# A change to a kernel

A Trainium2 kernel in raw Bass. Each change is traced through the code before it is run; then its result is given, and at the end why.

## The inputs

From the reference program:

~~~python
D_MODEL = 1024
BATCH = 1
SEQ = 1024
DEPTH = 1
D_MIX = 1024
HEAD_DIM = 64
BLOCK = 128
A_HEADS = 8
A_KV_HEADS = 2
A_REP = A_HEADS // A_KV_HEADS
A_WIDTH = A_HEADS * HEAD_DIM
WINDOW = 128
B_HEADS = 8
B_NOPE = 64
B_ROPE = 32
B_V = 64
B_WIDTH = B_HEADS * B_V
Q_LORA = 384
KV_LORA = 256
ROPE_BASE = 10000.0
EPS = 1e-6
IN_SIZES = (
    A_WIDTH,
    A_KV_HEADS * HEAD_DIM,
    A_KV_HEADS * HEAD_DIM,
    A_WIDTH,
    Q_LORA,
    KV_LORA,
    B_ROPE,
    B_WIDTH,
)
IN_COLS = int(sum(IN_SIZES))
kernel_name = "hymba_swa_sink_alibi_mla_encoder"
_drawn_inputs = setup_inputs
def setup_inputs(seed: int = 0) -> dict:
    key = jax.random.key(seed)
    ks = jax.random.split(key, 12)
    f32 = jnp.float32
    x = jax.random.normal(ks[0], (BATCH, SEQ, D_MODEL), f32)
    norm_mix = 1.0 + 0.01 * jax.random.normal(ks[1], (DEPTH, D_MODEL), f32)
    w_in = jax.random.normal(ks[2], (DEPTH, D_MODEL, IN_COLS), f32) * D_MODEL ** -0.5
    attn_sink = 0.5 * jax.random.normal(ks[3], (DEPTH, A_HEADS), f32)
    q_a_norm = 1.0 + 0.01 * jax.random.normal(ks[4], (DEPTH, Q_LORA), f32)
    w_uq = jax.random.normal(ks[5], (DEPTH, Q_LORA, B_HEADS * (B_NOPE + B_ROPE)), f32) * Q_LORA ** -0.5
    kv_a_norm = 1.0 + 0.01 * jax.random.normal(ks[6], (DEPTH, KV_LORA), f32)
    w_ukv = jax.random.normal(ks[7], (DEPTH, KV_LORA, B_HEADS * (B_NOPE + B_V)), f32) * KV_LORA ** -0.5
    w_out = jax.random.normal(ks[8], (DEPTH, D_MIX, D_MODEL), f32) * D_MIX ** -0.5
    final_norm = 1.0 + 0.01 * jax.random.normal(ks[9], (D_MODEL,), f32)
    return {"x": x, "norm_mix": norm_mix, "w_in": w_in, "attn_sink": attn_sink,
            "q_a_norm": q_a_norm, "w_uq": w_uq, "kv_a_norm": kv_a_norm, "w_ukv": w_ukv,
            "w_out": w_out, "final_norm": final_norm}
def setup_inputs(seed=0):
    import zlib
    import numpy as np
    out = dict(_drawn_inputs(seed))
    spreads = {}
    factors = {'norm_mix': 8.0, 'attn_sink': 8.0, 'q_a_norm': 8.0, 'kv_a_norm': 8.0, 'final_norm': 5.694}
    for name, (base, spread) in spreads.items():
        noise = np.random.default_rng([zlib.crc32(name.encode()), seed]).standard_normal(out[name].shape)
        drawn = base * np.exp(spread * noise) if base else spread * noise
        out[name] = __import__('jax').numpy.asarray(drawn.astype(out[name].dtype))
    for name, factor in factors.items():
        out[name] = (out[name] * factor).astype(out[name].dtype)
    return out
~~~

## The kernel

This version passes the check below. Parts that the changes do not touch are left out, as marked.

~~~python
from contextlib import ExitStack
import numpy as np
import concourse.bass as bass
from concourse import mybir
F32 = mybir.dt.float32
F32R = mybir.dt.float32r
ALU = mybir.AluOpType
ACT = mybir.ActivationFunctionType
AX = mybir.AxisListType
P = 128
SEQ = 1024
D = 1024
NT = SEQ // P
KT = D // P
HALF = 512
# ... lines 16 to 19 left out
ROPE = 32
HR = ROPE // 2
QK = HD + ROPE
QL = 384
KVL = 256
QLT = QL // P
KVLT = KVL // P
LT = QLT + KVLT
A_SCALE = HD ** -0.5
B_SCALE = QK ** -0.5
EPS = 1e-6
MASKED = 1e30
QA, KA, VA, GA, CQ = 0, 512, 640, 768, 1280
# ... lines 33 to 40 stand in the diff
def f(ap):
    return ap.bitcast(F32)
def encoder(nc, x, norm_mix, w_in, attn_sink, q_a_norm, w_uq, kv_a_norm, w_ukv, w_out, final_norm,
            rope_nat, rope_q, dist, out):
    q_scr = nc.dram_tensor("q_nope_scratch", [HEADS * HD, SEQ], F32, kind="Internal").ap()
    qr_scr = nc.dram_tensor("q_rope_scratch", [2, P, SEQ], F32, kind="Internal").ap()
    k_scr = nc.dram_tensor("k_nope_scratch", [HEADS * HD, SEQ], F32, kind="Internal").ap()
    kr_scr = nc.dram_tensor("k_rope_scratch", [ROPE, SEQ], F32, kind="Internal").ap()
    v_scr = nc.dram_tensor("v_scratch", [SEQ, HEADS * HD], F32, kind="Internal").ap()
    with ExitStack() as ctx:
        def sem(name):
            return ctx.enter_context(nc.semaphore(name))
        def at(name, kb, shape, dt=F32):
            return nc.alloc_sbuf_tensor_at(name, shape, dt, offset=BASE + int(kb * 1024))
        ident = at("ident", 0, [P, P])
        stat = at("stat", 0.5, [P, 96])
        sinkb = at("sinkb", 0.875, [P, HEADS])
        nsink = at("nsink", 0.90625, [P, HEADS])
        hT_hi = at("hT_hi", 1, [P, KT, SEQ], F32R)
        hT_lo = at("hT_lo", 33, [P, KT, SEQ], F32R)
        wn_hi = at("wn_hi", 65, [P, KT, NW], F32R)
        wn_lo = at("wn_lo", 90, [P, KT, NW], F32R)
        wn_raw = at("wn_raw", 115, [P, 3, NW])
        x_in = at("x_in", 124.5, [P, 2, D])
# ... lines 65 to 70 stand in the diff
        kr_t = at("kr_t", 154, [P, 4, NT, HR])
        r_nat = at("r_nat", 156, [P, 2, NT, HR])
        vA = at("vA", 157, [P, NT, GROUPS, P], F32R)
        latT_hi = at("latT_hi", 165, [P, LT, SEQ], F32R)
        latT_lo = at("latT_lo", 185, [P, LT, SEQ], F32R)
        uq_raw = at("uq_raw", 115, [P, QLT, HEADS, QK])
# ... lines 77 to 83 left out
        stage = at("stage", 89, [P, 4, HALF])
        r_tmp = at("r_tmp", 97, [P, 4, HALF])
# ... lines 86 to 90 left out
        w_raw = at("w_raw", 115, [P, 2, KT, P])
        w_hi = at("w_hi", 124.5, [P, 2, KT, P], F32R)
        w_lo = at("w_lo", 132.5, [P, 2, KT, P], F32R)
        distb = at("distb", 140.5, [P, 3 * P])
        p_w = at("p_w", 142, [P, 2, REP, 3 * P])
        ol_w = at("ol_w", 154, [HD, HALF])
        pT_wh = at("pT_wh", 197, [P, 2, HALF], F32R)
        pT_wl = at("pT_wl", 201, [P, 2, HALF], F32R)
        Y = at("Y", 165, [P, KT, SEQ])
        pT_hi = at("pT_hi", 1, [P, 2, NT, HALF], F32R)
        pT_lo = at("pT_lo", 33, [P, 2, NT, HALF], F32R)
# ... lines 102 to 106 left out
        ol_b = at("ol_b", 113, [HD, HALF])
# ... lines 108 to 111 left out
        wo_raw = at("wo_raw", 148.5, [P, 4, D])
        o_b = at("o_b", 197, [P, 2, HALF])
        OUT_KB = {"y_hi": (65, 73, 81, 5, 69, 37, 21, 53), "y_lo": (97, 101, 124.5, 9, 77, 41, 25, 57),
                  "wo_hi": (115, 105, 89, 13, 85, 45, 29, 61), "wo_lo": (119, 109, 1, 33, 93, 17, 49, 128.5)}
        y_hi, y_lo, wo_hi, wo_lo = ([at(f"{n}{k}", kb, [P, SEQ], F32R) for k, kb in enumerate(OUT_KB[n])]
                                    for n in ("y_hi", "y_lo", "wo_hi", "wo_lo"))
        x_r = at("x_r", 132.5, [P, 2, D])
        o_n = at("o_n", 140.5, [P, 2, D])
# ... lines 120 to 125 stand in the diff
            return stat[:, c:c + 4]
        nm_b, sum_b, r_b = stat[:, 40:44], stat[:, 44:48], stat[:, 32:36]
        ps = ctx.enter_context(nc.psum_tensor("ps", [P, 8, HALF], F32))
        s_id = sem("ident_ready")
        s_gmix, s_glat, s_rnat, s_rq, s_sink, s_dist, s_gfin = (
            sem(n) for n in ("g_mix_in", "g_lat_in", "rope_nat_in", "rope_q_in", "sink_in", "dist_in",
                             "g_fin_in"))
        s_x = [sem(f"x_in{i}") for i in range(2)]
        s_wn = [sem(f"wn_in{i}") for i in range(3)]
        s_chain = sem("dve_chain")
# ... lines 136 to 141 stand in the diff
        s_lT, s_lhi, s_latT = sem("lat_transposed"), sem("latT_hi_ready"), sem("latT_ready")
        s_krr = sem("k_rope_ready")
        s_uqi, s_ukvi = sem("uq_in"), sem("ukv_in")
        s_uqh, s_uq, s_ukvh, s_ukv = sem("uq_hi_ready"), sem("uq_ready"), sem("ukv_hi_ready"), sem("ukv_ready")
        s_up, s_upa, s_upd = sem("up_done"), sem("up_copied_act"), sem("up_copied_dve")
        s_st = [sem(f"stage_stored{i}") for i in range(4)]
        s_w = [sem(f"w_in{i}") for i in range(2)]
        s_wh, s_wr = sem("w_hi_ready"), sem("w_ready")
        s_g, s_ga, s_ge = sem("gated_done"), sem("gated_act"), sem("gated_evacuated")
        s_ws, s_wm, s_wnm, s_we, s_wrd, s_wp = (sem(n) for n in (
            "w_scores", "w_max", "w_negmax", "w_exp", "w_recip", "w_probs_pool"))
        s_wpd = sem("w_probs_dve")
        s_wT, s_wTh, s_wTl, s_wpv, s_wol, s_wo, s_wy = (sem(n) for n in (
            "w_transposed", "w_pT_hi", "w_pT_lo", "w_pv", "w_o_lo", "w_o", "w_y"))
        s_h0, s_h0l = sem("head0_hi"), sem("head0_split")
        s_vr, s_krl, s_qki = sem("v_raw_in"), sem("k_rope_in"), sem("qk_raw_in")
        s_sph, s_sph2, s_sp, s_sp2 = sem("qk_hi_split"), sem("v_hi_split"), sem("qk_split"), sem("v_split")
        s_bs, s_bm, s_be, s_br, s_bp = (sem(n) for n in (
            "b_scores", "b_negmax", "b_exp", "b_recip", "b_probs"))
        s_bT, s_bTh, s_bTl, s_bpv, s_bol, s_bo, s_by = (sem(n) for n in (
            "b_transposed", "b_pT_hi", "b_pT_lo", "b_pv", "b_o_lo", "b_o", "b_y"))
        s_woi = [sem(f"wo_in{i}") for i in range(4)]
        s_yh, s_yl, s_woh, s_wol2 = sem("y_hi_ready"), sem("y_ready"), sem("wo_hi_ready"), sem("wo_ready")
        s_o01 = sem("first_tiles_split")
        s_xr = [sem(f"x_again{i}") for i in range(2)]
        s_op, s_oadd, s_oss, s_ogain, s_ovar, s_orms, s_orstd, s_on0, s_on1 = (sem(n) for n in (
            "out_projected", "out_added", "out_ssq", "out_gained", "out_var", "out_rms", "out_rstd", "out_half0",
            "out_half1"))
        s_out = [sem(f"out_stored{i}") for i in range(2)]
# ... lines 171 to 188 left out
        M_COLS = [KA] + [QA + P * i for i in range(4)] + [GA + P * i for i in range(4)] \
            + [GB + P * i for i in range(4)]
        NM = len(M_COLS)
        N_WIN_JOB = 2 * (NM - 5)
        def beside(s):
            if s == 0:
                return N_WIN_JOB, range(KT)
# ... lines 196 to 204 left out
        B_GROUPS = B_UNITS // 4
        def nat_banks(t):
            return 2 + 2 * (t % 3), 3 + 2 * (t % 3)
        block = ctx.enter_context(nc.Block())
        @block.sync
# ... lines 210 to 239 stand in the diff
            sp.dma_start(ukv_raw[:, :, :, :],
                         w_ukv.rearrange("(k p) (h c) -> p k h c", p=P, c=P)).then_inc(s_ukvi, 16)
            sp.dma_start(r_q[:, :, :], rope_q).then_inc(s_rq, 16)
            def load_w(m):
                if m >= 2:
# ... lines 245 to 252 left out
            for j, (kind, t, h) in enumerate(UP):
                wait_up_copied(sp, j)
                src, cols = stage[:, j % 4, :], slice(h * HALF, (h + 1) * HALF)
                if kind == "r":
                    dst = qr_scr[t, :, cols]
                elif kind == "q":
                    dst = q_scr[t * P:(t + 1) * P, cols]
                elif kind == "kr":
                    dst, src = kr_scr[:, cols], stage[0:ROPE, j % 4, :]
                elif kind == "k":
                    dst = k_scr[t * P:(t + 1) * P, cols]
# ... lines 264 to 266 left out
            sp.wait_ge(s_hT, 2 * NT)
# ... lines 268 to 298 left out
            sp.dma_start(g_fin[:, :], final_norm.partition_broadcast(P)).then_inc(s_gfin, 16)
# ... lines 300 to 310 left out
            for t in range(NT):
                for c in range(2):
                    sp.wait_ge((s_on0, s_on1)[c], t + 1)
                    cols = slice(c * HALF, (c + 1) * HALF)
                    sp.dma_start(out[t * P:(t + 1) * P, cols], o_n[:, t % 2, cols]).then_inc(s_out[t % 2], 16)
# ... lines 316 to 320 left out
        def _(pool):
            def split(raw, hi, lo, done_hi, n_hi, done):
                nc.gpsimd.tensor_scalar(hi, raw, 1.0, 1.0, ALU.mult, ALU.mult).then_inc(done_hi, 1)
                pool.wait_ge(done_hi, n_hi)
                last = nc.gpsimd.tensor_tensor(lo, raw, f(hi), ALU.subtract)
                if done is not None:
                    last.then_inc(done, 1)
                return last
            nc.gpsimd.memset(ident[:, :], 0.0).then_inc(s_id, 1)
            pool.wait_ge(s_id, 1)
# ... lines 331 to 338 stand in the diff
                for k in range(QLT):
                    for dst, c, w in ((slice(0, 4), 0, HD), (4, HD, HR), (5, HD + HR, HR)):
                        hi, lo = uq_hi[:, k, dst, :], uq_lo[:, k, dst, :]
                        if w == HD:
                            hi, lo = (a.rearrange("p a (b c) -> p (a b) c", c=w) for a in (hi, lo))
# ... lines 344 to 346 left out
                        if part == 0:
                            last = nc.gpsimd.tensor_scalar(hi, raw, 1.0, 1.0, ALU.mult, ALU.mult)
                        else:
                            last = nc.gpsimd.tensor_tensor(lo, raw, f(hi), ALU.subtract)
# ... lines 351 to 354 left out
            for part in range(2):
                for k in range(KVLT):
                    for hi, lo, c in ((uk_hi, uk_lo, 0), (uv_hi, uv_lo, HD)):
                        raw = ukv_raw[:, k, :, c:c + HD]
                        if part == 0:
                            last = nc.gpsimd.tensor_scalar(hi[:, k, :, :], raw, 1.0, 1.0, ALU.mult, ALU.mult)
                        else:
                            last = nc.gpsimd.tensor_tensor(lo[:, k, :, :], raw, f(hi[:, k, :, :]), ALU.subtract)
# ... lines 363 to 365 left out
            def split_w(m):
# ... lines 367 to 371 left out
                split(w_raw[:, m % 2, :, :], w_hi[:, m % 2, :, :], w_lo[:, m % 2, :, :], s_wh, m + 1, s_wr)
            def probs_w(u):
                pool.wait_ge(s_wrd, u + 1)
                w = len(w_keys(u)) * P
                for r in range(POOL_R):
                    nc.gpsimd.tensor_scalar(p_w[:, u % 2, r, 0:w], p_w[:, u % 2, r, 0:w], w_col(5, u)[:, r:r + 1],
                                            0.5, ALU.mult, ALU.mult).then_inc(s_wp, 1)
            def gate_w(u):
# ... lines 380 to 386 left out
                nc.gpsimd.tensor_tensor(y, y, o_w[:, u % 2, :, :], ALU.mult).then_inc(s_wy, 1)
            for m in range(NM - 3):
                split_w(m)
            for s in range(W_UNITS + 2):
                if s < W_UNITS:
                    probs_w(s)
                if s == W_UNITS:
                    pool.wait_ge(s_h0, 1)
                    nc.gpsimd.tensor_tensor(k_lo[:, 0, :], k_raw[:, :], f(k_hi[:, 0, :]),
                                            ALU.subtract).then_inc(s_h0l, 1)
# ... lines 397 to 400 left out
            def split_piece(h, i):
                hp = h % 2
                if i in (0, 3):
# ... lines 404 to 408 left out
                    nc.gpsimd.tensor_scalar(hi[:, hp, :], raw[:, :], 1.0, 1.0, ALU.mult,
                                            ALU.mult).then_inc(s_sph, 1)
                elif i < 6:
# ... lines 412 to 415 left out
                    last = nc.gpsimd.tensor_tensor(lo[:, hp, c], raw[:, c], f(hi[:, hp, c]), ALU.subtract)
                    if i in (2, 5):
                        last.then_inc(s_sp, 1)
                elif i == 7:
# ... lines 420 to 424 left out
                    split(raw, vB[:, hp, :, 0:HD], vB[:, hp, :, HD:P], s_sph2, h + 1, s_sp2)
            def probs_b(U):
                pool.wait_ge(s_br, U + 1)
                nc.gpsimd.tensor_scalar(p_b[:, (U + 1) % 4, :], p_b[:, (U + 1) % 4, :], r_b[:, U % 4:U % 4 + 1], 0.5,
                                        ALU.mult, ALU.mult).then_inc(s_bp, 1)
            def gate_b(j, c):
# ... lines 431 to 433 left out
                y = Y[:, 4 + j, c * HALF:(c + 1) * HALF]
                nc.gpsimd.tensor_tensor(y, y, o_b[:, c, :], ALU.mult).then_inc(s_by, 1)
            def wo_hi_k(k):
                pool.wait_ge(s_woi[k % 4], 16 * (k // 4 + 1))
                nc.gpsimd.tensor_scalar(wo_hi[k][:, :], wo_raw[:, k % 4, :], 1.0, 1.0, ALU.mult, ALU.mult) \
                    .then_inc(s_woh, 1)
            def first_piece(k, i):
                cols = slice((i + 1) % 2 * HALF, ((i + 1) % 2 + 1) * HALF)
# ... lines 442 to 445 left out
                elif i < 3:
                    pool.wait_ge(s_woh, k + 1)
                    nc.gpsimd.tensor_tensor(wo_lo[k][:, cols], wo_raw[:, k % 4, cols], f(wo_hi[k][:, cols]),
                                            ALU.subtract)
                else:
                    pool.wait_ge(s_yh, k + 1)
                    last = nc.gpsimd.tensor_tensor(y_lo[k][:, cols], Y[:, k, cols], f(y_hi[k][:, cols]),
                                                   ALU.subtract)
# ... lines 454 to 476 left out
        def _(act):
            def h_hi(t):
                for a in range(2):
                    act.wait_ge(s_xT, 2 * t + a + 1)
                    nc.scalar.activation(hT_hi[:, 4 * a:4 * a + 4, t * P:(t + 1) * P],
                                         ps[:, a, :].rearrange("p (k c) -> p k c", c=P),
# ... lines 483 to 501 stand in the diff
                                     ps[:, 0, :].rearrange("p (k c) -> p k c", c=P), ACT.Copy)
                nc.scalar.activation(latT_hi[:, 4, t * P:(t + 1) * P], ps[:, 1, 0:P],
                                     ACT.Copy).then_inc(s_lhi, 1)
            for t in range(NT):
# ... lines 506 to 520 stand in the diff
                nc.scalar.activation(lrms, lvar, ACT.Sqrt).then_inc(s_lrms, 1)
            lat_hi(NT - 2)
            lat_hi(NT - 1)
            for j, (kind, t, h) in enumerate(UP):
                if kind in BY_DVE:
                    continue
# ... lines 527 to 529 left out
                n = ROPE if kind == "kr" else P
                if kind == "q":
                    nc.scalar.activation(stage[:, j % 4, :], ps[:, UP_BANK[j % 8], :], ACT.Copy,
                                         scale=B_SCALE).then_inc(s_upa, 1)
                else:
                    nc.scalar.activation(stage[0:n, j % 4, :], ps[0:n, UP_BANK[j % 8], :],
                                         ACT.Copy).then_inc(s_upa, 1)
            def evac_g(g):
                m, cols, bank = g // 2, slice(g % 2 * HALF, (g % 2 + 1) * HALF), g_bank(g)
                act.wait_ge(s_g, g + 1)
                if m == 0:
                    wait_all_stored(act)
                    for q in range(GROUPS):
                        for half in (0, HD):
                            last = nc.scalar.activation(k_hi2[half:half + HD, q, cols],
                                                        ps[HD * q:HD * (q + 1), bank, :], ACT.Copy)
                elif m < 5:
                    for q in range(2):
                        h = 2 * (m - 1) + q
                        last = nc.scalar.activation(q_st[0:HD, h, cols], ps[HD * q:HD * (q + 1), bank, :],
                                                    ACT.Copy, scale=-A_SCALE / SLOPE[h])
                else:
                    last = nc.scalar.activation(Y[:, m - 5, cols], ps[:, bank, :], ACT.Tanh, scale=0.5)
                last.then_inc(s_ga, 1)
            def exp_w(u, r):
# ... lines 555 to 557 left out
                nc.scalar.activation(p, p, ACT.Exp, bias=w_col(0, u)[:, r:r + 1], scale=-1.0,
                                     accum_out=w_col(3, u)[:, r:r + 1])
# ... lines 560 to 562 left out
            def pT_w_hi(c):
# ... lines 564 to 566 left out
                nc.scalar.activation(pT_wh[:, c % 2, :], ps[:, 4 + c % 2, :], ACT.Copy).then_inc(s_wTh, 1)
            def o_w_lo(u):
# ... lines 569 to 571 left out
                nc.scalar.activation(ol_w[:, :], ps[HD:P, 7, :], ACT.Copy).then_inc(s_wol, 1)
            for g in range(N_WIN_JOB):
                evac_g(g)
            def head0_hi():
# ... lines 576 to 578 left out
                nc.scalar.activation(k_hi[:, 0, :], k_raw[:, :], ACT.Copy).then_inc(s_h0, 1)
                nc.scalar.activation(q_hi[:, 0, :], q_raw[:, :], ACT.Copy).then_inc(s_h0, 1)
# ... lines 581 to 602 left out
            def exp_b(U):
# ... lines 604 to 607 left out
                nc.scalar.activation(p_b[:, (U + 1) % 4, :], ps[:, b:b + 2, :].rearrange("p b c -> p (b c)"), ACT.Exp,
                                     bias=nm_b[:, U % 4:U % 4 + 1],
                                     accum_out=sum_b[:, U % 4:U % 4 + 1]).then_inc(s_be, 1)
            def pT_b_hi(U, a):
# ... lines 612 to 615 left out
                nc.scalar.activation(pT_hi[:, G % 2, 4 * a:4 * a + 4, U % 4 * P:(U % 4 + 1) * P],
                                     ps[:, 4 + a, :].rearrange("p (k c) -> p k c", c=P),
                                     ACT.Copy).then_inc(s_bTh, 1)
            def o_b_lo(G):
# ... lines 620 to 622 left out
                nc.scalar.activation(ol_b[:, :], ps[HD:P, 6 + G % 2, :], ACT.Copy).then_inc(s_bol, 1)
            def y_hi_part(k, c):
# ... lines 625 to 629 left out
                cols = slice(c * HALF, (c + 1) * HALF)
                last = nc.scalar.activation(y_hi[k][:, cols], Y[:, k, cols], ACT.Copy)
                if c == 1:
                    last.then_inc(s_yh, 1)
            for U in range(B_UNITS + 7):
                if U == 2:
                    act.wait_ge(s_vr, 16)
                    act.wait_ge(s_g, 2 * NM)
                    nc.scalar.activation(vB[:, 0, :, 0:HD], v_raw[:, :, 0:HD], ACT.Copy).then_inc(s_sph2, 1)
# ... lines 639 to 660 left out
            for t in range(NT):
                for c in range(2):
                    act.wait_ge(s_oadd, 2 * t + c + 1)
                    cols = slice(c * HALF, (c + 1) * HALF)
                    nc.scalar.activation(x_r[:, t % 2, cols], o_n[:, t % 2, cols], ACT.Square, scale=D ** -0.5,
                                         accum_out=oss[:, 2 * (t % 2) + c:2 * (t % 2) + c + 1]).then_inc(s_oss, 1)
                act.wait_ge(s_ovar, t + 1)
                nc.scalar.activation(rms[:, t:t + 1], var[:, t:t + 1], ACT.Sqrt).then_inc(s_orms, 1)
                act.wait_ge(s_ogain, t + 1)
                act.wait_ge(s_orstd, t + 1)
                nc.scalar.activation(o_n[:, t % 2, 0:HALF], o_n[:, t % 2, 0:HALF], ACT.Copy,
                                     scale=rstd[:, t:t + 1]).then_inc(s_on0, 1)
        @block.vector
        def _(dve):
            chain = [0]
            def link(ins):
                chain[0] += 1
                ins.then_inc(s_chain, 1)
                dve.wait_ge(s_chain, chain[0])
            def h_lo(t):
                for a in range(2):
                    dve.wait_ge(s_hhi, 2 * t + a + 1)
                    nc.vector.tensor_tensor(hT_lo[:, 4 * a:4 * a + 4, t * P:(t + 1) * P],
# ... lines 684 to 704 stand in the diff
                cols = slice(t * P, (t + 1) * P)
                nc.vector.tensor_tensor(latT_lo[:, 0:4, cols], ps[:, 0, :].rearrange("p (k c) -> p k c", c=P),
                                        f(latT_hi[:, 0:4, cols]), ALU.subtract)
                nc.vector.tensor_tensor(latT_lo[:, 4, cols], ps[:, 1, 0:P], f(latT_hi[:, 4, cols]),
                                        ALU.subtract).then_inc(s_latT, 1)
            dve.wait_ge(s_glat, 32)
            for t in range(NT):
                a, b = nat_banks(t)
                dve.wait_ge(s_va, t + 1)
                nc.vector.tensor_tensor(vA[:, t, :, HD:P], ps[:, a, 0:P].rearrange("p (g c) -> p g c", c=HD),
                                        f(vA[:, t, :, 0:HD]), ALU.subtract)
                dve.wait_ge(s_lss, t + 1)
                nc.vector.tensor_scalar(lvar[:, 0:1], lss[:, 0:1], 1.0 / QL, EPS, ALU.mult, ALU.add)
                nc.vector.tensor_scalar(lvar[:, 1:2], lss[:, 1:2], 1.0 / KVL, EPS, ALU.mult,
                                        ALU.add).then_inc(s_lvar, 1)
                if t >= 2:
# ... lines 721 to 730 stand in the diff
            lat_lo(NT - 1)
            dve.wait_ge(s_rnat, 16)
            x1, x2, cos, sin = kr_n[:, :, 0:HR], kr_n[:, :, HR:ROPE], r_nat[:, 0, :, :], r_nat[:, 1, :, :]
            for i, (a, b) in enumerate(((x1, cos), (x2, sin), (x1, sin), (x2, cos))):
                last = nc.vector.tensor_tensor(kr_t[:, i, :, :], a, b, ALU.mult)
            link(last)
            nc.vector.tensor_tensor(kr_r[:, :, 0:HR], kr_t[:, 0, :, :], kr_t[:, 1, :, :], ALU.subtract)
            nc.vector.tensor_tensor(kr_r[:, :, HR:ROPE], kr_t[:, 2, :, :], kr_t[:, 3, :, :],
                                    ALU.add).then_inc(s_krr, 1)
            dve.wait_ge(s_rq, 16)
            for j, (kind, t, h) in enumerate(UP):
                if kind == "r" and t == 1:
                    x1, x2 = ps[:, UP_BANK[(j - 1) % 8], :], ps[:, UP_BANK[j % 8], :]
                    cos, sin = (r_q[:, i, h * HALF:(h + 1) * HALF] for i in range(2))
# ... lines 745 to 749 left out
                    for i, (a, b) in enumerate(((x1, cos), (x2, sin), (x1, sin), (x2, cos))):
                        last = nc.vector.tensor_tensor(r_tmp[:, i, :], a, b, ALU.mult)
                    link(last)
                    nc.vector.tensor_tensor(stage[:, (j - 1) % 4, :], r_tmp[:, 0, :], r_tmp[:, 1, :],
                                            ALU.subtract)
                    nc.vector.tensor_tensor(stage[:, j % 4, :], r_tmp[:, 2, :], r_tmp[:, 3, :],
                                            ALU.add).then_inc(s_upd, 2)
# ... lines 757 to 760 left out
            def evac_g(g):
                m, cols, bank = g // 2, slice(g % 2 * HALF, (g % 2 + 1) * HALF), g_bank(g)
                dve.wait_ge(s_ga, g + 1)
                if m == 0:
                    for q in range(GROUPS):
                        for half in (0, HD):
                            last = nc.vector.tensor_tensor(k_lo2[half:half + HD, q, cols],
                                                           ps[HD * q:HD * (q + 1), bank, :],
                                                           f(k_hi2[half:half + HD, q, cols]), ALU.subtract)
                elif m < 5:
                    for q in range(2):
                        h = 2 * (m - 1) + q
                        last = nc.vector.scalar_tensor_tensor(
                            out=q_st[HD:P, h, cols], in0=ps[HD * q:HD * (q + 1), bank, :],
                            scalar=-A_SCALE / SLOPE[h], in1=f(q_st[0:HD, h, cols]), op0=ALU.mult,
                            op1=ALU.subtract)
                else:
                    last = nc.vector.scalar_tensor_tensor(out=Y[:, m - 5, cols], in0=Y[:, m - 5, cols],
                                                          scalar=1.0, in1=ps[:, bank, :], op0=ALU.add,
                                                          op1=ALU.mult)
                last.then_inc(s_ge, 1)
            def max_w(u, r):
# ... lines 783 to 788 left out
                nc.vector.tensor_tensor_reduce(out=p_w[:, u % 2, r, 0:w], in0=distb[:, c0:c0 + w],
                                               in1=ps[:, r, 0:w], scale=SLOPE[h],
                                               scalar=nsink[:, h:h + 1], op0=ALU.add, op1=ALU.min,
                                               accum_out=w_col(0, u)[:, r:r + 1]).then_inc(s_wm, 1)
            def sink_w(u):
                g = u % GROUPS
                dve.wait_ge(s_wm, REP * (u + 1))
                nc.vector.tensor_tensor(w_col(2, u), w_col(0, u), nsink[:, REP * g:REP * (g + 1)],
                                        ALU.subtract).then_inc(s_wnm, 1)
# ... lines 798 to 808 left out
            def pT_w_lo(c):
                dve.wait_ge(s_wTh, c + 1)
                nc.vector.tensor_tensor(pT_wl[:, c % 2, :], ps[:, 4 + c % 2, :], f(pT_wh[:, c % 2, :]),
                                        ALU.subtract).then_inc(s_wTl, 1)
# ... lines 813 to 826 left out
            def head0_lo():
                dve.wait_ge(s_h0, 2)
                nc.vector.tensor_tensor(q_lo[:, 0, :], q_raw[:, :], f(q_hi[:, 0, :]), ALU.subtract).then_inc(s_h0l, 1)
# ... lines 830 to 865 left out
            def pT_b_lo(U, a):
                dve.wait_ge(s_bTh, 2 * U + a + 1)
                at_ = (slice(None), U // 4 % 2, slice(4 * a, 4 * a + 4), slice(U % 4 * P, (U % 4 + 1) * P))
                nc.vector.tensor_tensor(pT_lo[at_], ps[:, 4 + a, :].rearrange("p (k c) -> p k c", c=P),
                                        f(pT_hi[at_]), ALU.subtract).then_inc(s_bTl, 1)
            def o_b_sum(G):
# ... lines 872 to 875 left out
                nc.vector.tensor_tensor(o_b[q:q + HD, G % 2, :], ps[0:HD, 6 + G % 2, :], ol_b[:, :],
                                        ALU.add).then_inc(s_bo, 1)
            def out_lo(k):
                dve.wait_ge(s_yh, k + 1)
                nc.vector.tensor_tensor(y_lo[k][:, :], Y[:, k, :], f(y_hi[k][:, :]), ALU.subtract).then_inc(s_yl, 1)
                dve.wait_ge(s_woh, k + 1)
                nc.vector.tensor_tensor(wo_lo[k][:, :], wo_raw[:, k % 4, :], f(wo_hi[k][:, :]),
                                        ALU.subtract).then_inc(s_wol2, 1)
            for U in range(B_UNITS + 7):
                if 1 <= U <= B_UNITS:
                    recip_b(U - 1)
                if U == 2:
                    dve.wait_ge(s_sph2, 1)
                    nc.vector.tensor_tensor(vB[:, 0, :, HD:P], v_raw[:, :, 0:HD], f(vB[:, 0, :, 0:HD]),
                                            ALU.subtract).then_inc(s_sp2, 1)
# ... lines 891 to 901 left out
            for k in range(4, KT):
                out_lo(k)
            dve.wait_ge(s_gfin, 16)
            for t in range(NT):
                for c in range(2):
                    cols = slice(c * HALF, (c + 1) * HALF)
# ... lines 908 to 912 left out
                    nc.vector.tensor_tensor(o_n[:, t % 2, cols], ps[:, 2 * (t % 4) + c, :],
                                            x_r[:, t % 2, cols], ALU.add).then_inc(s_oadd, 1)
                    if c == 0:
                        dve.wait_ge(s_oss, 2 * t + 1)
                        nc.vector.tensor_tensor(o_n[:, t % 2, cols], o_n[:, t % 2, cols], g_fin[:, cols],
                                                ALU.mult).then_inc(s_ogain, 1)
                dve.wait_ge(s_oss, 2 * t + 2)
                nc.vector.tensor_scalar(var[:, t:t + 1], oss[:, 2 * (t % 2):2 * (t % 2) + 1],
                                        oss[:, 2 * (t % 2) + 1:2 * (t % 2) + 2], EPS, ALU.add,
                                        ALU.add).then_inc(s_ovar, 1)
                dve.wait_ge(s_orms, t + 1)
                nc.vector.reciprocal(rstd[:, t:t + 1], rms[:, t:t + 1]).then_inc(s_orstd, 1)
                dve.wait_ge(s_orstd, t + 1)
                nc.vector.scalar_tensor_tensor(out=o_n[:, t % 2, HALF:], in0=o_n[:, t % 2, HALF:],
                                               scalar=rstd[:, t:t + 1], in1=g_fin[:, HALF:], op0=ALU.mult,
                                               op1=ALU.mult).then_inc(s_on1, 1)
        @block.tensor
        def _(pe):
            def three(o, a_hi, a_lo, b_hi, b_lo, first, last):
                nc.tensor.matmul(o, a_hi, b_hi, start=first, stop=False)
# ... lines 933 to 940 stand in the diff
                        c = 4 * a + k
                        last = nc.tensor.transpose(ps[:, a, k * P:(k + 1) * P], x_n[:, t % 2, c * P:(c + 1) * P],
                                                   ident[:, :])
                    last.then_inc(s_xT, 1)
            def natural(t, c, ks):
# ... lines 946 to 951 stand in the diff
                    last.then_inc((s_pA, s_pB)[c], 1)
            def turn_lat(t):
                pe.wait_ge(s_lat, t + 1)
                if t == 0:
                    pe.wait_ge(s_hT, 2 * NT)
                else:
                    pe.wait_ge(s_latT, t)
                for k in range(LT):
# ... lines 960 to 983 stand in the diff
                natural(t, 0, range(KT))
                if t == 3:
                    turn_lat(0)
                natural(t, 1, range(KT))
                turn_lat(t - 2)
            for j, (kind, t, h) in enumerate(UP):
                o = ps[:, UP_BANK[j % 8], :]
                cols = slice(h * HALF, (h + 1) * HALF)
# ... lines 992 to 1006 left out
                if kind in ("r", "q"):
                    c = 4 + t if kind == "r" else t
                    for k in range(QLT):
                        last = three(o, uq_hi[:, k, c, :], uq_lo[:, k, c, :], latT_hi[:, k, cols],
                                     latT_lo[:, k, cols], k == 0, k == QLT - 1)
                elif kind == "kr":
                    for i in range(4):
                        last = nc.tensor.transpose(o[0:ROPE, i * P:(i + 1) * P], kr_r[:, 4 * h + i, :], ident[:, :])
                elif kind == "k":
                    for k in range(KVLT):
                        wh, wl = (a[:, k, 2 * t:2 * t + 2, :].rearrange("p a c -> p (a c)") for a in (uk_hi, uk_lo))
                        last = three(o, wh, wl, latT_hi[:, QLT + k, cols], latT_lo[:, QLT + k, cols],
                                     k == 0, k == KVLT - 1)
                else:
                    toks = slice(t * P, (t + 1) * P)
# ... lines 1022 to 1026 left out
            def gated(g, ks):
                m, cols = g // 2, slice(g % 2 * HALF, (g % 2 + 1) * HALF)
                if ks[0] == 0:
# ... lines 1030 to 1034 left out
                for k in ks:
                    last = three(ps[:, g_bank(g), :], w_hi[:, m % 2, k, :], w_lo[:, m % 2, k, :],
                                 hT_hi[:, k, cols], hT_lo[:, k, cols], k == 0, k == KT - 1)
                if ks[-1] == KT - 1:
# ... lines 1039 to 1088 left out
            for s in range(W_UNITS + 1):
                g, ks = beside(s)
# ... lines 1091 to 1100 left out
                ks = ks[len(ks) // 2:]
# ... lines 1102 to 1209 left out
~~~

## The check

Each version is built for the chip and then run in the instruction-level simulator with its race detector on. The run must end, and the outputs must be finite and agree with the reference within bounds. A version can fail by a data race, a semaphore race, a deadlock, NaN or inf, wrong values, a read of memory that it has not written, or a refusal by the build. The simulator fills memory that was never written with NaN and refuses most reads of bytes that still belong to an earlier tile.

## Change 1, to the kernel above

~~~diff
--- before.py
+++ after.py
@@ -33,8 +33,8 @@
 CKV = CQ + QL
 KR = CKV + KVL
 GB = KR + ROPE
-NA = P + KVL + ROPE
-NW = NA + QL
+NA = P + QL
+NW = NA + KVL + ROPE
 BASE = 16512
 POOL_R = 3
 SLOPE = [2.0 ** -(h + 1) for h in range(HEADS)]
@@ -65,6 +65,8 @@
         x_n = at("x_n", 132.5, [P, 2, D])
         g_mix = at("g_mix", 140.5, [P, D])
         g_lat = at("g_lat", 144.5, [P, QL + KVL])
+        g_row = at("g_row", 201, [KT, P])
+        g_col = at("g_col", 204, [P, KT])
         lat = at("lat", 147, [P, 2, QL + KVL])
         kr_n = at("kr_n", 152, [P, NT, ROPE])
         kr_r = at("kr_r", 153, [P, NT, ROPE])
@@ -120,6 +122,7 @@
         g_fin = at("g_fin", 201, [P, D])
         oss = stat[:, 36:40]
         ssq, var, rms, rstd = (stat[:, 8 * i:8 * i + 8] for i in range(4))
+        sq_b = stat[:, 48:49]
         lss, lvar, lrms, lrstd = (stat[:, 32 + 2 * i:34 + 2 * i] for i in range(4))
         def w_col(kind, u):
             c = 48 + 24 * (u % 2) + 4 * kind
@@ -136,6 +139,7 @@
         s_ssq, s_var, s_rms, s_xn = sem("ssq_ready"), sem("var_ready"), sem("rms_ready"), sem("xn_ready")
         s_xT, s_hhi, s_hT = sem("xT_done"), sem("hT_hi_ready"), sem("hT_ready")
         s_wnh, s_wnr = sem("wn_hi_ready"), sem("wn_ready")
+        s_grow, s_gcol, s_gT, s_gb = sem("g_row_in"), sem("g_col_ready"), sem("g_turned"), sem("g_broadcast")
         s_pA, s_pB = sem("natA_done"), sem("natB_done")
         s_va, s_lss, s_lvar, s_lrms, s_lat = (sem(n) for n in (
             "va_hi_ready", "lat_ssq_ready", "lat_var_ready", "lat_rms_ready", "lat_ready"))
@@ -210,30 +214,36 @@
         def _(sp):
             def load_x(t):
                 if t >= 2:
-                    sp.wait_ge(s_xn, t - 1)
+                    sp.wait_ge(s_xn, 2 * (t - 1))
                 sp.dma_start(x_in[:, t % 2, :], x[t * P:(t + 1) * P, :]).then_inc(s_x[t % 2], 16)
             def load_wn(k):
                 if k >= 3:
-                    sp.wait_ge(s_wnr, k - 2)
+                    sp.wait_ge(s_wnr, 2 * (k - 2))
                 rows = w_in[k * P:(k + 1) * P, :]
+                sp.dma_start(wn_raw[:, k % 3, P:NW], rows[:, CQ:GB]).then_inc(s_wn[k % 3], 16)
                 sp.dma_start(wn_raw[:, k % 3, 0:P], rows[:, VA:VA + P]).then_inc(s_wn[k % 3], 16)
-                sp.dma_start(wn_raw[:, k % 3, P:NA], rows[:, CKV:CKV + KVL + ROPE]).then_inc(s_wn[k % 3], 16)
-                sp.dma_start(wn_raw[:, k % 3, NA:NW], rows[:, CQ:CQ + QL]).then_inc(s_wn[k % 3], 16)
             load_x(0)
-            sp.dma_start(g_mix[:, :], norm_mix.partition_broadcast(P)).then_inc(s_gmix, 16)
+            sp.dma_start(g_row[:, :], norm_mix.rearrange("(k c) -> k c", c=P)).then_inc(s_grow, 16)
+            load_wn(0)
             load_x(1)
-            load_wn(0)
             load_wn(1)
+            load_wn(2)
             load_x(2)
-            load_wn(2)
-            for t in range(3, NT):
-                load_wn(t)
-                load_x(t)
+            load_wn(3)
+            load_x(3)
+            load_wn(4)
+            load_wn(5)
+            load_x(4)
+            load_wn(6)
+            load_x(5)
+            load_wn(7)
+            load_x(6)
+            load_x(7)
             sp.dma_start(g_lat[:, 0:QL], q_a_norm.partition_broadcast(P)).then_inc(s_glat, 16)
             sp.dma_start(g_lat[:, QL:QL + KVL], kv_a_norm.partition_broadcast(P)).then_inc(s_glat, 16)
             sp.dma_start(r_nat[:, :, :, :], rope_nat).then_inc(s_rnat, 16)
             sp.dma_start(sinkb[:, :], attn_sink.partition_broadcast(P)).then_inc(s_sink, 16)
-            sp.wait_ge(s_wnr, KT)
+            sp.wait_ge(s_wnr, 2 * KT)
             sp.dma_start(uq_raw[:, :, :, :],
                          w_uq.rearrange("(k p) (h c) -> p k h c", p=P, c=QK)).then_inc(s_uqi, 16)
             sp.wait_ge(s_pB, NT)
@@ -331,8 +341,10 @@
             nc.gpsimd.affine_select(out=ident[:, :], in_=ident[:, :], compare_op=ALU.not_equal, fill=1.0,
                                     base=0, pattern=[[-1, P]], channel_multiplier=1).then_inc(s_id, 1)
             for k in range(KT):
-                pool.wait_ge(s_wn[k % 3], 48 * (k // 3 + 1))
-                split(wn_raw[:, k % 3, :], wn_hi[:, k, :], wn_lo[:, k, :], s_wnh, k + 1, s_wnr)
+                pool.wait_ge(s_wnh, k + 1)
+                for w0, w1 in ((0, NA), (NA, NW)):
+                    nc.gpsimd.tensor_tensor(wn_lo[:, k, w0:w1], wn_raw[:, k % 3, w0:w1], f(wn_hi[:, k, w0:w1]),
+                                            ALU.subtract).then_inc(s_wnr, 1)
             pool.wait_ge(s_uqi, 16)
             pool.wait_ge(s_xT, 2 * NT)
             for part in range(2):
@@ -483,19 +495,51 @@
                                          ACT.Copy).then_inc(s_hhi, 1)
             act.wait_ge(s_id, 2)
             nc.scalar.activation(oss[:, 0:1], ident[:, 0:1], ACT.Sqrt)
-            for t in range(NT):
-                if t == 3:
-                    h_hi(t - 1)
+            def square_x(t):
                 act.wait_ge(s_x[t % 2], 16 * (t // 2 + 1))
                 if t >= 2:
                     act.wait_ge(s_xT, 2 * (t - 1))
-                nc.scalar.activation(x_n[:, t % 2, :], x_in[:, t % 2, :], ACT.Square,
-                                     accum_out=ssq[:, t:t + 1]).then_inc(s_ssq, 1)
+                if t == 0:
+                    nc.scalar.activation(x_n[:, 0, 0:HALF], x_in[:, 0, 0:HALF], ACT.Square, scale=D ** -0.5,
+                                         accum_out=ssq[:, 0:1]).then_inc(s_ssq, 1)
+                else:
+                    nc.scalar.activation(x_n[:, t % 2, :], x_in[:, t % 2, :], ACT.Square,
+                                         accum_out=ssq[:, t:t + 1]).then_inc(s_ssq, 1)
                 act.wait_ge(s_var, t + 1)
                 nc.scalar.activation(rms[:, t:t + 1], var[:, t:t + 1], ACT.Sqrt).then_inc(s_rms, 1)
-                if t >= 1 and t != 3:
-                    h_hi(t - 1)
-            h_hi(NT - 1)
+            def wn_hi_k(k):
+                act.wait_ge(s_wn[k % 3], 32 * (k // 3 + 1))
+                nc.scalar.activation(wn_hi[:, k, :], wn_raw[:, k % 3, :], ACT.Copy).then_inc(s_wnh, 1)
+            def keep_g(a):
+                act.wait_ge(s_gb, a + 1)
+                nc.scalar.activation(g_mix[:, a * HALF:(a + 1) * HALF], ps[:, 6 + a, :],
+                                     ACT.Copy).then_inc(s_gmix, 1)
+            square_x(0)
+            wn_hi_k(0)
+            keep_g(0)
+            h_hi(0)
+            square_x(1)
+            wn_hi_k(1)
+            keep_g(1)
+            h_hi(1)
+            wn_hi_k(2)
+            square_x(2)
+            wn_hi_k(3)
+            h_hi(2)
+            wn_hi_k(4)
+            square_x(3)
+            wn_hi_k(5)
+            square_x(4)
+            h_hi(3)
+            wn_hi_k(6)
+            square_x(5)
+            h_hi(4)
+            wn_hi_k(7)
+            square_x(6)
+            h_hi(5)
+            square_x(7)
+            h_hi(6)
+            h_hi(7)
             def lat_hi(t):
                 act.wait_ge(s_lT, t + 1)
                 nc.scalar.activation(latT_hi[:, 0:4, t * P:(t + 1) * P],
@@ -506,15 +550,14 @@
                 a, b = nat_banks(t)
                 act.wait_ge(s_pA, t + 1)
                 nc.scalar.activation(vA[:, t, :, 0:HD], ps[:, a, 0:P].rearrange("p (g c) -> p g c", c=HD),
-                                     ACT.Copy)
+                                     ACT.Copy).then_inc(s_va, 1)
                 if t >= 2:
                     act.wait_ge(s_lT, t - 1)
-                nc.scalar.activation(lat[:, t % 2, QL:QL + KVL], ps[:, a, P:P + KVL], ACT.Square,
-                                     accum_out=lss[:, 1:2])
-                nc.scalar.activation(kr_n[:, t, :], ps[:, a, P + KVL:NA], ACT.Copy).then_inc(s_va, 1)
+                nc.scalar.activation(lat[:, t % 2, 0:QL], ps[:, a, P:NA], ACT.Square, accum_out=lss[:, 0:1])
                 act.wait_ge(s_pB, t + 1)
-                nc.scalar.activation(lat[:, t % 2, 0:QL], ps[:, b, 0:QL], ACT.Square,
-                                     accum_out=lss[:, 0:1]).then_inc(s_lss, 1)
+                nc.scalar.activation(kr_n[:, t, :], ps[:, b, KVL:KVL + ROPE], ACT.Copy)
+                nc.scalar.activation(lat[:, t % 2, QL:QL + KVL], ps[:, b, 0:KVL], ACT.Square,
+                                     accum_out=lss[:, 1:2]).then_inc(s_lss, 1)
                 if t >= 2:
                     lat_hi(t - 2)
                 act.wait_ge(s_lvar, t + 1)
@@ -684,21 +727,40 @@
                                             ps[:, a, :].rearrange("p (k c) -> p k c", c=P),
                                             f(hT_hi[:, 4 * a:4 * a + 4, t * P:(t + 1) * P]),
                                             ALU.subtract).then_inc(s_hT, 1)
-            for t in range(NT):
-                if t == 3:
-                    h_lo(t - 1)
-                dve.wait_ge(s_ssq, t + 1)
-                nc.vector.tensor_scalar(var[:, t:t + 1], ssq[:, t:t + 1], 1.0 / D, EPS, ALU.mult,
-                                        ALU.add).then_inc(s_var, 1)
+            def norm_x(t):
+                if t == 0:
+                    dve.wait_ge(s_x[0], 16)
+                    link(nc.vector.tensor_tensor_reduce(out=x_n[:, 0, HALF:], in0=x_in[:, 0, HALF:],
+                                                        in1=x_in[:, 0, HALF:], scale=1.0 / D, scalar=EPS,
+                                                        op0=ALU.mult, op1=ALU.add, accum_out=sq_b))
+                    dve.wait_ge(s_ssq, 1)
+                    nc.vector.tensor_tensor(var[:, 0:1], ssq[:, 0:1], sq_b, ALU.add).then_inc(s_var, 1)
+                else:
+                    dve.wait_ge(s_ssq, t + 1)
+                    nc.vector.tensor_scalar(var[:, t:t + 1], ssq[:, t:t + 1], 1.0 / D, EPS, ALU.mult,
+                                            ALU.add).then_inc(s_var, 1)
                 dve.wait_ge(s_rms, t + 1)
                 link(nc.vector.reciprocal(rstd[:, t:t + 1], rms[:, t:t + 1]))
-                if t == 0:
-                    dve.wait_ge(s_gmix, 16)
-                nc.vector.scalar_tensor_tensor(out=x_n[:, t % 2, :], in0=x_in[:, t % 2, :],
-                                               scalar=rstd[:, t:t + 1], in1=g_mix[:, :], op0=ALU.mult,
-                                               op1=ALU.mult).then_inc(s_xn, 1)
-                if t >= 1 and t != 3:
-                    h_lo(t - 1)
+                for a in range(2):
+                    cols = slice(a * HALF, (a + 1) * HALF)
+                    if t < 2:
+                        dve.wait_ge(s_gb, a + 1)
+                        gain = ps[:, 6 + a, :]
+                    else:
+                        dve.wait_ge(s_gmix, a + 1)
+                        gain = g_mix[:, cols]
+                    nc.vector.scalar_tensor_tensor(out=x_n[:, t % 2, cols], in0=x_in[:, t % 2, cols],
+                                                   scalar=rstd[:, t:t + 1], in1=gain, op0=ALU.mult,
+                                                   op1=ALU.mult).then_inc(s_xn, 1)
+            dve.wait_ge(s_gT, 1)
+            nc.vector.tensor_copy(g_col[:, :], ps[:, 3, 0:KT]).then_inc(s_gcol, 1)
+            for t in range(4):
+                norm_x(t)
+                if t < 3:
+                    h_lo(t)
+            for t in range(4, NT):
+                norm_x(t)
+                h_lo(t - 1)
             h_lo(NT - 1)
             def lat_lo(t):
                 dve.wait_ge(s_lhi, t + 1)
@@ -721,10 +783,10 @@
                     lat_lo(t - 2)
                 dve.wait_ge(s_lrms, t + 1)
                 link(nc.vector.reciprocal(lrstd, lrms))
-                nc.vector.scalar_tensor_tensor(out=lat[:, t % 2, 0:QL], in0=ps[:, b, 0:QL],
+                nc.vector.scalar_tensor_tensor(out=lat[:, t % 2, 0:QL], in0=ps[:, a, P:NA],
                                                scalar=lrstd[:, 0:1], in1=g_lat[:, 0:QL], op0=ALU.mult,
                                                op1=ALU.mult)
-                nc.vector.scalar_tensor_tensor(out=lat[:, t % 2, QL:QL + KVL], in0=ps[:, a, P:P + KVL],
+                nc.vector.scalar_tensor_tensor(out=lat[:, t % 2, QL:QL + KVL], in0=ps[:, b, 0:KVL],
                                                scalar=lrstd[:, 1:2], in1=g_lat[:, QL:QL + KVL],
                                                op0=ALU.mult, op1=ALU.mult).then_inc(s_lat, 1)
             lat_lo(NT - 2)
@@ -933,8 +995,8 @@
                 nc.tensor.matmul(o, a_hi, b_lo, start=False, stop=False)
                 return nc.tensor.matmul(o, a_lo, b_hi, start=False, stop=last)
             def turn_x(t):
-                pe.wait_ge(s_xn, t + 1)
                 for a in range(2):
+                    pe.wait_ge(s_xn, 2 * t + a + 1)
                     if t >= 1:
                         pe.wait_ge(s_hT, 2 * t - 1 + a)
                     for k in range(4):
@@ -946,6 +1008,12 @@
                 w0, w1 = ((0, NA), (NA, NW))[c]
                 toks = slice(t * P, (t + 1) * P)
                 for k in ks:
+                    if t < 3 and c == 0 and k in (0, 4):
+                        pe.wait_ge(s_hT, 2 * t + 1 + k // 4)
+                    if t == 0 or (t == 1 and k < 3):
+                        pe.wait_ge(s_wnr, 2 * k + c + 1)
+                    if t == 2 and c == 0 and k == 0:
+                        pe.wait_ge(s_gmix, 2)
                     last = three(ps[:, nat_banks(t)[c], 0:w1 - w0], hT_hi[:, k, toks], hT_lo[:, k, toks],
                                  wn_hi[:, k, w0:w1], wn_lo[:, k, w0:w1], k == 0, k == KT - 1)
                 if ks[-1] == KT - 1:
@@ -960,24 +1028,40 @@
                     last = nc.tensor.transpose(ps[:, k // 4, k % 4 * P:(k % 4 + 1) * P],
                                                lat[:, t % 2, k * P:(k + 1) * P], ident[:, :])
                 last.then_inc(s_lT, 1)
-            pe.wait_ge(s_id, 2)
-            turn_x(0)
-            turn_x(1)
-            for k in range(KT - 2):
-                for t in range(3):
-                    if k == 0:
-                        pe.wait_ge(s_hT, 2 * (t + 1))
-                    pe.wait_ge(s_wnr, k + 1)
+            def both(t, ks):
+                for k in ks:
                     for c in range(2):
                         natural(t, c, range(k, k + 1))
-                    if k == 0 and t == 0:
-                        turn_x(2)
-                if k >= 1:
-                    turn_x(2 + k)
-            pe.wait_ge(s_wnr, KT)
-            for t in range(3):
-                for c in range(2):
-                    natural(t, c, range(KT - 2, KT))
+            def spin(n):
+                for _ in range(n):
+                    nc.tensor.transpose(ps[:, 2, 0:P], ident[:, :], ident[:, :])
+            pe.wait_ge(s_id, 2)
+            spin(8)
+            pe.wait_ge(s_grow, 16)
+            nc.tensor.transpose(ps[:, 3, 0:KT], g_row[:, :], ident[0:KT, 0:KT]).then_inc(s_gT, 1)
+            pe.wait_ge(s_gcol, 1)
+            for a in range(2):
+                for k in range(4):
+                    last = nc.tensor.transpose(ps[:, 6 + a, k * P:(k + 1) * P],
+                                               g_col[:, 4 * a + k:4 * a + k + 1].to_broadcast([P, P]), ident[:, :])
+                last.then_inc(s_gb, 1)
+            spin(4)
+            turn_x(0)
+            both(0, (0,))
+            turn_x(1)
+            both(0, (1,))
+            both(1, (0, 1))
+            both(0, (2,))
+            both(1, (2,))
+            turn_x(2)
+            both(0, (3,))
+            both(1, (3,))
+            both(2, range(4))
+            turn_x(3)
+            for k in range(4, KT):
+                for t in range(3):
+                    both(t, (k,))
+                turn_x(k)
             for t in range(3, NT):
                 pe.wait_ge(s_hT, 2 * (t + 1))
                 pe.wait_ge(s_lat, t - 2)
~~~

### Trace

1. Hunks in order.
 - Columns: NA becomes 512, and NW stays 800.
 - New buffers: `g_row` at 201, `g_col` at 204. New column: `sq_b` (stat 48).
 - New semaphores: `s_grow`, `s_gcol`, `s_gT`, `s_gb`.
 - SP: `s_xn` and `s_wnr` now count two per tile, there are two DMAs per weight chunk, and the load order is new.
 - Pool: only the low halves of `wn`, in two pieces.
 - ACT: `square_x`, `wn_hi_k`, `keep_g`, an unrolled schedule, and the natural phase with q-latent in bank a and kv/rope in bank b.
 - DVE: `norm_x` in halves, with gain from PSUM banks 6/7 for t<2, `g_col`, and swapped banks for the latents.
 - PE: waits inside `natural`, `both`, `spin`, and the gain turned through banks 3, 6 and 7.

2. Columns. CQ=1280, CKV=1664, KR=1920, GB=1952. `rows[:, CQ:GB]` is 672 wide, and `wn_raw[..., P:NW]` is 800-128=672. The layout is value 0:128, q-latent 128:512, kv 512:768, rope 768:800. `natural` c=0 writes 512 columns, exactly one bank, and c=1 writes 288. Readers take `ps[:, a, P:NA]` (384), `ps[:, b, 0:KVL]` (256) and `ps[:, b, KVL:KVL+ROPE]` (32), so every width agrees.

3. New space. `g_row` takes 512 bytes from 201 KiB and `g_col` 32 bytes from 204 KiB. `latT_lo` runs 185 to 205 KiB, so its k=4 slice covers both. Can it overwrite them early? `lat_lo` waits on `s_lhi`, which ACT raises after `s_lT`, which PE raises in `turn_lat`, long after PE's in-order gain transposes. The overlap is ordered. `sq_b` shares a column with `w_col(0,0)`, which DVE writes only in the later window phase.

4. Gain values. `g_row[k,c]` is norm_mix[128k+c]. The transpose with `ident[0:KT, 0:KT]` gives a [128,8] result in bank 3. DVE waits `s_gT` 1, copies it to `g_col` and raises `s_gcol`; PE waits for that. Transposing a broadcast column gives out[p,c]=g_col[c,k], so bank 6 holds columns 0:512 on every partition and bank 7 the rest. `ident` is complete at `s_id` 2, waited for before `spin`. Every operand has a writer.

5. Does any PE write strike a live bank? `spin` writes bank 2, which nobody reads until `natural(0)` has rewritten it from k=0. Bank 3 gets `natural(0,1)` after `s_gcol`. Banks 6/7 get `natural(2)`: it waits `s_gmix` 2, so both `keep_g` reads are done, and `turn_x(1)` already required `s_xn` 4, so `norm_x(1)`'s reads are done. These are closed.

6. First-tile norm. ACT sums x²/D over the first half using `scale=D ** -0.5`. DVE's `tensor_tensor_reduce` gives the second half times 1/D, starting from EPS, the same argument pattern `max_w` uses with its starting bound. It is passed to `link`, which waits for completion before `sq_b` is read. `var` is their sum, equal to mean plus EPS. ACT writes `x_n` 0:512 and DVE 512:1024; the later overwrite of both follows `s_rms` 1. The multiply has one PSUM tensor input, which the Trainium skill's PSUM page allows.

7. Slot reuse by number. `load_x(2)` waits `s_xn` 2, both halves of tile 0; `load_x(7)` waits 12, both halves of tile 5. `square_x(2)` waits `s_xT` 2, `turn_x(0)` complete. `load_wn(3)` waits `s_wnr` 2, chunk 0 fully subtracted, which follows ACT's high copy through `s_wnh`. ACT waits 32 for chunk 0 and 64 for chunk 3, two DMAs each. No chunk 3 increment can arrive before ACT passed 32. `uq_raw` waits `s_wnr` 16. None is off by one.

8. Can PE read an unready weight or token? `natural(0,c)` waits `s_wnr` 2k+c+1: for k=0, 1 then 2; for k=7, 15 then 16. Tile 1 at k=3 follows tile 0 at k=3 in PE order, and tile 2 follows both. Token waits sit at k=0 and k=4: for tile 0, `s_hT` 1 and 2; for tile 2, 5 and 6. The k=1..3 and c=1 matmuls follow those. Tiles from 3 wait `s_hT` 2(t+1), with all weights already met.

9. Deadlock, start. DVE needs `s_gT`, which PE gives after the ident and `g_row`. `norm_x(0)` needs `s_gb` 1 and 2, raised before PE waits on `s_xn`. ACT: `square_x(0)`, `wn_hi_k(0)`, `keep_g(0)`, `h_hi(0)`; each source precedes its wait. PE's `both(0,(0,))` needs `s_hT` 1 and `s_wnr` 2, both reachable. `both(0,(2,))` needs chunk 2 after `h_hi(1)`, which PE's earlier `turn_x(1)` feeds.

10. Deadlock, middle and last. `turn_x(3)` needs `norm_x(3)`, hence `square_x(3)`, behind `wn_hi_k(4)`, whose load needs `s_wnr` 4. `turn_x(4)` needs `s_xn` 9, then `s_hT` 7 from `h_lo(3)`; DVE does `norm_x(4)` before `h_lo(3)`, and ACT does `square_x(4)` before `h_hi(3)`, so the order agrees. At k=6, chunk 6 came through `wn_hi_k(6)` before `square_x(5)`. `square_x(6)` sits behind `wn_hi_k(7)`, load needing `s_wnr` 10. `turn_x(7)` needs `square_x(7)`, load needing `s_xn` 12. No cycle appears.

11. Natural phase. `s_va` now fires after the value copy alone; DVE reads bank a's 0:P and the finished `vA` high part, so data are ready. `kr_n` and both squares precede `s_lss` on ACT's FIFO. DVE writes `lat` only after `s_lrms`, following both squares. `lss` is rewritten for t+1 only after ACT waited `s_lvar` t+1. PE reuse waits `s_lat` t-2.

12. Are there same-bank reads by two engines? Yes. ACT's q-latent Square on bank a may overlap DVE's `vA` subtract, and `keep_g(0)` may overlap `norm_x(0)` on bank 6. The Trainium skill's PSUM page says that simultaneous ScalarE and VectorE reads of one bank and quadrant collide on silicon. Both are reads of settled data, with no write involved. Whether the simulator's detector counts a pair of reads is not shown, so this remains the open risk, and it would be B.

13. Weighing. Values, counts, slots and progress all close. The riskiest new access is PE's tile 2 write over the gain banks, closed by `pe.wait_ge(s_gmix, 2)` together with `turn_x(1)`'s `s_xn` wait. Only the unordered read pairs in step 12 hold back confidence. The forecast is a pass.

Verdict before the run: it passes the check (chance of passing: 77 in 100).

### Result

The version failed with a data race.

~~~text
PsumBankConflict: PSUM bank conflict (core 0): DVE READ(ps) and the earlier Activation READ(ps) both use PSUM bank 6, partitions 0-31, and nothing orders them: the earlier instruction is Activation instruction #5 and engine DVE is only synchronized with Activation instructions through #3.
Prior Instruction I-924 : ACT Activation wait:S[g_broadcast]>=1 out=[dt.float32@g_mix_60_set:[[1024, 128], [1, 512]]] in=[dt.float32@ps_set+3072:[[4096, 128], [1, 512]], 0, 1, 0] func=ActivationFunctionType.Copy  update:S[g_mix_in]++1
Current Instruction I-2184 : DVE TensorScalarPtr wait:S[g_broadcast]>=1 out=[dt.float32@x_n_59_set:[[2048, 128], [1, 512]]] in=[dt.float32@x_in_58_set:[[2048, 128], [1, 512]], dt.float32@stat_50_set+24:[[96, 128], [1, 1]], dt.float32@ps_set+3072:[[4096, 128], [1, 512]]] op0=AluOpType.mult reverse0=False op1=AluOpType.mult reverse1=False apply_transpose=False is_tensor_scalar_addr=False is_scalar_tensor_tensor=True is_tensor_tensor_scan=False negate_second_output=False  update:S[xn_ready]++1
~~~

## Trying a fix

Step 12 found this fault. The message's Activation instruction #5 is `keep_g(0)`; the DVE read of bank 6 is `norm_x(0)`, synchronized only through #3. A repair must order both tiles' gain reads before `keep_g`, and ACT's bank-a Square before DVE's `vA` subtract.

~~~diff
--- before.py
+++ after.py
@@ -512,4 +512,5 @@
                 nc.scalar.activation(wn_hi[:, k, :], wn_raw[:, k % 3, :], ACT.Copy).then_inc(s_wnh, 1)
             def keep_g(a):
+                act.wait_ge(s_xn, 3 + a)
                 act.wait_ge(s_gb, a + 1)
                 nc.scalar.activation(g_mix[:, a * HALF:(a + 1) * HALF], ps[:, 6 + a, :],
@@ -517,8 +518,8 @@
             square_x(0)
             wn_hi_k(0)
-            keep_g(0)
             h_hi(0)
             square_x(1)
             wn_hi_k(1)
+            keep_g(0)
             keep_g(1)
             h_hi(1)
@@ -551,8 +552,9 @@
                 act.wait_ge(s_pA, t + 1)
                 nc.scalar.activation(vA[:, t, :, 0:HD], ps[:, a, 0:P].rearrange("p (g c) -> p g c", c=HD),
-                                     ACT.Copy).then_inc(s_va, 1)
+                                     ACT.Copy)
                 if t >= 2:
                     act.wait_ge(s_lT, t - 1)
-                nc.scalar.activation(lat[:, t % 2, 0:QL], ps[:, a, P:NA], ACT.Square, accum_out=lss[:, 0:1])
+                nc.scalar.activation(lat[:, t % 2, 0:QL], ps[:, a, P:NA], ACT.Square,
+                                     accum_out=lss[:, 0:1]).then_inc(s_va, 1)
                 act.wait_ge(s_pB, t + 1)
                 nc.scalar.activation(kr_n[:, t, :], ps[:, b, KVL:KVL + ROPE], ACT.Copy)
~~~

`s_xn` 3 and 4 follow the last DVE reads of banks 6 and 7. Both copies now stand after `h_hi(0)` and `square_x(1)`, all that `norm_x(1)` needs from ACT, so no cycle forms. `s_gmix` still reaches 2 before tile 2. `s_va` again follows every ACT read of bank a, still once per tile. The remaining risk is another conflict hidden behind the first, perhaps at a left-out line; a pass is more likely. Chance of passing: 86 in 100.

The patched version passed the check.

The run shows that the two repairs together pass the check; the patched version was not run on a chip. It cures the fault by real ordering. The `keep_g` and the `s_va` hunks were not run apart, so neither is proven alone. ACT's copies no longer overlap DVE's gain reads, and the `vA` subtract waits for the Square. The sentence before the patch that says what a repair must order is too strict. `norm_x(1)` waits for `s_rms` 2, which ACT raised after `keep_g(0)`, so its read of bank 6 was already ordered after that copy. For each unordered pair, an order in either direction removes the conflict. The `s_gb` wait left in `keep_g` is redundant.

## Why change 1 failed

The rule comes from the message and from the Trainium skill's PSUM page: two engines on one bank and quadrant collide, reads against reads included. Before the change the gain reached `g_mix` in SBUF by DMA, and `s_va` followed all of ACT's reads of bank a. A chip would be harmed if the reads overlapped: the page reports `PSUM_COLLISION` and mostly wrong data for a ScalarE read with a VectorE read.

The trace in hindsight. Step 12 found the place, then discounted it as "reads of settled data, with no write involved". It left open whether the detector counts two reads, and step 13 still forecast a pass. The passing code pointed the other way: `s_va` came after all ACT reads of bank a, and DVE's first read of that bank waited for it. 

Step 12's first pair, on bank a, was unordered too. The patched version moves that increment; no run shows the pair failing alone. Step 11 checked data readiness there, not the bank.

Step 12 also missed a pair: on bank 7, `norm_x(1)` and `keep_g(1)` both read with no order between them, since `s_rms` 2 comes before `keep_g(1)` on ACT and the copy waited only for `s_gb` 2. Step 5 asked about PE writes, and its answer holds. Step 13's riskiest access was the wrong one. The semaphore counts of steps 7 to 10 stand.

To carry over. When a change lets ACT and DVE both read a PSUM bank, or moves an increment earlier among several reads of one bank, check that semaphores order every cross-engine pair on the same bank and quadrant, reads included.
